# A change to a kernel

A Trainium2 kernel in Tile. Each change is traced through the code before it is run; then its result is given, and at the end why.

## The inputs

From the reference program:

~~~python
D_MODEL = 2048
BATCH = 1
SEQ = 512
DEPTH = 1
CONV_WIDTH = D_MODEL // 2
CONV_K = 3
HEAD_DIM = 128
ATTN_WIDTH = D_MODEL // 2
N_HEADS = ATTN_WIDTH // HEAD_DIM
D_FF = 4 * D_MODEL
BLOCK_Q = 128
EPS = 1e-6
SPLIT_SIZES = (CONV_WIDTH, CONV_WIDTH, CONV_WIDTH,
               ATTN_WIDTH, ATTN_WIDTH, ATTN_WIDTH,
               N_HEADS, D_MODEL, D_MODEL)
IN_COLS = sum(SPLIT_SIZES)
SPLIT_POINTS = tuple(int(v) for v in np.cumsum(SPLIT_SIZES)[:-1])
kernel_name = "hybrid_conv_fox_gated_block"
_drawn_inputs = setup_inputs
def setup_inputs(seed: int = 0) -> dict:
    key = jax.random.key(seed)
    ks = jax.random.split(key, 14)
    nrm = jax.random.normal
    x = nrm(ks[0], (BATCH, SEQ, D_MODEL), jnp.float32)
    g_mix = 1.0 + 0.02 * nrm(ks[1], (DEPTH, D_MODEL), jnp.float32)
    w_in = nrm(ks[2], (DEPTH, D_MODEL, IN_COLS), jnp.float32) * D_MODEL ** -0.5
    b_f = 2.0 + 0.5 * nrm(ks[3], (DEPTH, N_HEADS), jnp.float32)
    b_gate = 0.02 * nrm(ks[4], (DEPTH, 2 * D_MODEL), jnp.float32)
    conv_w = nrm(ks[5], (DEPTH, CONV_K, CONV_WIDTH), jnp.float32) * CONV_K ** -0.5
    w_conv_out = nrm(ks[6], (DEPTH, CONV_WIDTH, D_MODEL), jnp.float32) * CONV_WIDTH ** -0.5
    w_attn_out = nrm(ks[7], (DEPTH, ATTN_WIDTH, D_MODEL), jnp.float32) * ATTN_WIDTH ** -0.5
    w_mix_out = nrm(ks[8], (DEPTH, D_MODEL, D_MODEL), jnp.float32) * D_MODEL ** -0.5
    g_mlp = 1.0 + 0.02 * nrm(ks[9], (DEPTH, D_MODEL), jnp.float32)
    w_ff1 = nrm(ks[10], (DEPTH, D_MODEL, D_FF), jnp.float32) * D_MODEL ** -0.5
    w_ff2 = nrm(ks[11], (DEPTH, D_FF, D_MODEL), jnp.float32) * D_FF ** -0.5
    g_final = 1.0 + 0.02 * nrm(ks[12], (D_MODEL,), jnp.float32)
    return {"x": x, "g_mix": g_mix, "w_in": w_in, "b_f": b_f, "b_gate": b_gate,
            "conv_w": conv_w, "w_conv_out": w_conv_out, "w_attn_out": w_attn_out,
            "w_mix_out": w_mix_out, "g_mlp": g_mlp, "w_ff1": w_ff1, "w_ff2": w_ff2,
            "g_final": g_final}
def setup_inputs(seed=0):
    import zlib
    import numpy as np
    out = dict(_drawn_inputs(seed))
    spreads = {}
    factors = {'g_mix': 2.867, 'b_gate': 8.0, 'g_mlp': 11.716, 'g_final': 8.474}
    for name, (base, spread) in spreads.items():
        noise = np.random.default_rng([zlib.crc32(name.encode()), seed]).standard_normal(out[name].shape)
        drawn = base * np.exp(spread * noise) if base else spread * noise
        out[name] = __import__('jax').numpy.asarray(drawn.astype(out[name].dtype))
    for name, factor in factors.items():
        out[name] = (out[name] * factor).astype(out[name].dtype)
    return out
~~~

## The kernel

This version passes the check below.

~~~python
from contextlib import ExitStack
import concourse.bass as bass
import concourse.tile as tile
from concourse import mybir
from concourse._compat import with_exitstack
from concourse.masks import make_identity
F32 = mybir.dt.float32
F32R = mybir.dt.float32r
BF16 = mybir.dt.bfloat16
AF = mybir.ActivationFunctionType
ALU = mybir.AluOpType
AX = mybir.AxisListType
P = 128
S = 512
D = 2048
KT = D // P
NT = S // P
HS = S // 2
CW = D // 2
CT = CW // P
AW = D // 2
NH = AW // P
DFF = 4 * D
EPS = 1e-6
NEG = -1.0e30
COL_K, COL_Q = 3 * CW + AW, 3 * CW
COL_AV = 3 * CW + 2 * AW
COL_F = COL_AV + AW
COL_GC = COL_F + NH
COL_GA = COL_GC + D
VW = AW // 4
V1W = (AW // 2 + NH) // 2
QSCALE = float(P) ** -0.5
WBUF, SHIFT, PAD = 33 * 64, 16, 16
ORDER = ("A11", "A12", "S4", "S2", "S3", "S1", "A22")
PLACE = {"A11": 0, "A12": 1, "S4": 2, "S2": 3, "S1": 4, "S3": 5, "A22": 6}
@with_exitstack
def tile_hybrid_block(ctx: ExitStack, tc, x, g_mix, w_in, b_f, b_gate, conv_w, w_conv_out,
                      w_attn_out, w_mix_out, g_mlp, w_ff1, w_ff2, g_final, out):
    nc = tc.nc
    x, out = x[0], out[0]
    w_in, w_conv_out, w_attn_out, w_mix_out = w_in[0], w_conv_out[0], w_attn_out[0], w_mix_out[0]
    w_ff1, w_ff2 = w_ff1[0], w_ff2[0]
    const = ctx.enter_context(tc.tile_pool(name="const", bufs=1))
    stat = ctx.enter_context(tc.tile_pool(name="stat", bufs=2))
    main = ctx.enter_context(tc.tile_pool(name="main", bufs=1))
    pp = ExitStack()
    psum = pp.enter_context(tc.tile_pool(name="psum", bufs=1, space=bass.MemoryType.PSUM, reuse_waits="tile"))
    dram = ctx.enter_context(tc.tile_pool(name="dram", bufs=1, space=bass.MemoryType.DRAM))
    def phase(name):
        return tc.tile_pool(name=name, bufs=1, reuse_waits="tile")
    def bank(i, name):
        return psum.tile([P, S], F32, tag=f"p{i}", name=name)
    def pair(i, dt, name):
        return main.tile([P, 2, D], dt, tag=f"t{i}", name=name)
    def otile(shape, name, dt=F32):
        return main.tile(shape, dt, tag="o", name=name, bufs=5)
    v_d = dram.tile([NT, P, AW], F32, name="v_d")
    kq_d = dram.tile([2, NH, P, S], F32, name="kq_d")
    z_d = dram.tile([3, CT, P, S], F32, name="z_d")
    g_d = dram.tile([2, KT, P, S], F32, name="g_d")
    y_d = dram.tile([CT, P, S], F32, name="y_d")
    a_d = dram.tile([CT, P, S], F32, name="a_d")
    x1_d = dram.tile([NT, P, D], F32, name="x1_d")
    c_d = [dram.tile([P, 2, HS], F32, name=f"c_d{i}") for i in range(DFF // S)]
    s_d = [dram.tile([P, 7, 2, 4, HS], F32, name=f"s_d{i}") for i in range(DFF // 1024)]
    warm = const.tile([P, 1], F32, name="warm")
    nc.vector.memset(warm, 0.0)
    nc.scalar.activation(out=warm, in_=warm, func=AF.Square)
    ident = const.tile([P, P], F32, name="ident")
    make_identity(nc, ident)
    mhalf = const.tile([P, 1], F32, name="mhalf")
    nc.gpsimd.memset(mhalf, -0.5)
    NV = 4 * KT + 3 * CT
    cols = const.tile([P, NV], F32, name="cols")
    bf = const.tile([P, NH], F32, name="bf")
    fl = const.tile([P, NT, NH], F32, name="fl")
    gmixT, gmlpT = cols[:, 0:KT], cols[:, KT:2 * KT]
    bgT = cols[:, 2 * KT:4 * KT]
    cwT = cols[:, 4 * KT:]
    def split(src, hi, lo):
        nc.scalar.activation(out=hi, in_=src, func=AF.Copy)
        nc.vector.tensor_tensor(out=lo, in0=src, in1=hi.bitcast(F32), op=ALU.subtract)
    def sub(out, a, b):
        nc.vector.tensor_tensor(out=out, in0=a, in1=b, op=ALU.subtract)
    def add(out, a, b):
        nc.vector.tensor_tensor(out=out, in0=a, in1=b, op=ALU.add)
    def parts(shape, at=0):
        q, w = shape[1:]
        return tuple(main.tile([P, WBUF], F32R, tag=tag, name=tag, bufs=2)[:, at:at + q * w]
                     .rearrange("p (q c) -> p q c", q=q) for tag in ("th", "tl"))
    otile([P, 2, V1W], "lay")
    for i in range(4):
        main.tile([P, KT // 2, V1W], F32, tag=f"x{i}", name="lay")
    main.tile([P, PAD], F32, tag="pad", name="lay")
    parts([P, 4, S])
    for i in range(7):
        pair(i, F32, "lay")
    def mm_cols(ps, Sx, hi, lo, first):
        ps = ps[0].rearrange("p (j s) -> p j s", j=2)
        nq = hi.shape[1]
        for part in range(2):
            for q in range(nq):
                Sh, Sl = Sx(q)
                for j in range(2):
                    o, js = ps[:, j, :], slice(j * P, (j + 1) * P)
                    if part == 0:
                        nc.tensor.matmul(o, hi[:, q, js], Sh, start=first and q == 0 and j == 0, stop=False,
                                         skip_group_check=True)
                        nc.tensor.matmul(o, hi[:, q, js], Sl, start=False, stop=False, skip_group_check=True)
                    else:
                        nc.tensor.matmul(o, lo[:, q, js], Sh, start=False, stop=q == nq - 1, skip_group_check=True)
    def mm_rows(ps, Sx, hi, lo, first):
        nq, w = hi.shape[1], hi.shape[2]
        for b in range(2):
            o = ps[b][:, :w] if len(ps) == 2 else ps[0][:, b * w:(b + 1) * w]
            begin = first and (b == 0 or len(ps) == 2)
            ts = slice(b * P, (b + 1) * P)
            for part in range(2):
                for q in range(nq):
                    Sh, Sl = (e[:, ts] for e in Sx(q))
                    if part == 0:
                        nc.tensor.matmul(o, Sh, hi[:, q, :], start=begin and q == 0, stop=False, skip_group_check=True)
                        nc.tensor.matmul(o, Sl, hi[:, q, :], start=False, stop=False, skip_group_check=True)
                    else:
                        nc.tensor.matmul(o, Sh, lo[:, q, :], start=False, stop=q == nq - 1, skip_group_check=True)
    def moving(t):
        return lambda q: (t[:, 0, q, :], t[:, 1, q, :])
    free, later = [0, 1, 2, 3], []
    class Group:
        def __init__(self, view, c1, c2, w, ST, mm, banks, put, scale=1.0):
            self.view, self.cs, self.w, self.ST, self.mm, self.banks = view, (c1, c2), w, ST, mm, banks
            self.put, self.scale, self.at = put, scale, {}
        def load(self, i, j):
            t = main.tile([P, KT // 2, self.w], F32, tag=f"x{free[0]}", name=f"x{i}{j}")
            self.at[i, j] = free.pop(0)
            c = self.cs[j]
            src = self.view[:, c:c + self.w].rearrange("(q two p) c -> two p q c", two=2, p=P)
            nc.sync.dma_start(out=t, in_=src[i])
            return t
        def acc(self, which):
            return [bank(i, which) for i in self.banks["abcd".index(which)]]
        def run(self, ps, n, src, first):
            hi, lo = parts([P, KT // 2, self.w], SHIFT if self.w == HS else 0)
            split(src, hi, lo)
            self.mm(ps, self.ST(n), hi, lo, first)
        def snap(self, ps, scale=1.0):
            s = otile([P, 2, self.w], "o")
            if len(ps) == 1:
                nc.scalar.activation(out=s, in_=ps[0][:, :2 * self.w].rearrange("p (b c) -> p b c", b=2), func=AF.Copy,
                                     scale=scale)
            else:
                for b in range(2):
                    nc.scalar.activation(out=s[:, b, :], in_=ps[b][:, :self.w], func=AF.Copy, scale=scale)
            return s
        def plus(self, s, ps, scale=1.0):
            if len(ps) == 1:
                pairs = [(s, ps[0][:, :2 * self.w].rearrange("p (b c) -> p b c", b=2))]
            else:
                pairs = [(s[:, b, :], ps[b][:, :self.w]) for b in range(2)]
            for o, p in pairs:
                if scale == 1.0:
                    add(o, p, o)
                else:
                    nc.vector.scalar_tensor_tensor(out=o, in0=p, scalar=scale, in1=o, op0=ALU.mult, op1=ALU.add)
        def done(self, *ij):
            free.append(self.at.pop(ij))
        def head(self, keep=False):
            X = self.X = {}
            X[0, 0], X[1, 0] = self.load(0, 0), self.load(1, 0)
            self.a = self.acc("a")
            self.run(self.a, "A11", X[0, 0], True)
            s1 = self.snap(self.a)
            b = self.acc("b")
            self.run(b, "A12", X[1, 0], True)
            self.plus(s1, b)
            if not keep:
                self.done(0, 0)
                self.done(1, 0)
            self.put(0, 0, s1)
        def tail(self):
            if self.at:
                X = self.X
            else:
                X = {(i, 0): self.load(i, 0) for i in range(2)}
            X[0, 1], X[1, 1] = self.load(0, 1), self.load(1, 1)
            a = self.a
            c = self.acc("c")
            self.run(c, "S4", X[1, 1], True)
            while later:
                later.pop(0)()
            sub(X[0, 0], X[0, 1], X[0, 0])
            sub(X[0, 1], X[1, 1], X[0, 1])
            sub(X[1, 1], X[1, 1], X[0, 0])
            self.run(a, "S2", X[1, 1], False)
            sub(X[1, 0], X[1, 0], X[1, 1])
            self.done(1, 1)
            s2 = self.snap(a)
            d = self.acc("d")
            self.run(d, "S3", X[0, 1], True)
            self.done(0, 1)
            d1 = self.snap(d, self.scale)
            self.run(a, "S1", X[0, 0], False)
            self.done(0, 0)
            s4 = self.snap(a, self.scale)
            add(d1, d1, s4)
            self.put(1, 1, d1)
            self.plus(s4, c, self.scale)
            self.put(0, 1, s4)
            self.run(d, "A22", X[1, 0], False)
            self.done(1, 0)
            self.plus(s2, d)
            self.put(1, 0, s2)
    def eights(t, w=S):
        return tuple(t[:, e].rearrange("p (k s) -> p k s", s=w) for e in range(2))
    def wchunk(view, k0, c0, slot):
        raw = main.tile([P, 4, S], F32, tag=f"x{slot}", name="raw")
        nc.sync.dma_start(out=raw, in_=view[k0 * P:(k0 + 4) * P, c0:c0 + S].rearrange("(q p) c -> p q c", p=P))
        hi, lo = parts([P, 4, S])
        split(raw, hi, lo)
        return hi, lo
    turns = [0]
    def slot(slots):
        turns[0] += 1
        return slots[turns[0] % len(slots)]
    def gemm_t(view, kt, c0, act, banks, consume, slots=(0, 3, 2)):
        ps = [bank(i, "pt") for i in banks]
        for k0 in range(0, kt, 4):
            hi, lo = wchunk(view, k0, c0, slot(slots))
            for j in range(4):
                js = slice(j * P, (j + 1) * P)
                for q in range(4):
                    k = k0 + q
                    xh, xl = act(k)
                    nc.tensor.matmul(ps[j], hi[:, q, js], xh, start=k == 0, stop=False)
                    nc.tensor.matmul(ps[j], hi[:, q, js], xl, start=False, stop=False)
                    nc.tensor.matmul(ps[j], lo[:, q, js], xh, start=False, stop=k == kt - 1)
        for j in range(4):
            consume(j, ps[j])
    def mm3(ps, xh, xl, hi, lo, first, last):
        nc.tensor.matmul(ps, xh, hi, start=first, stop=False)
        nc.tensor.matmul(ps, xh, lo, start=False, stop=False)
        nc.tensor.matmul(ps, xl, hi, start=False, stop=last)
    def gemm_n(view, kt, c0, act, banks, consume, toks=range(NT), slots=(0, 3, 2), between={}):
        ps = {t: bank(i, "pn") for t, i in zip(toks, banks)}
        for k0 in range(0, kt, 4):
            hi, lo = wchunk(view, k0, c0, slot(slots))
            for t in toks:
                for q in range(4):
                    xh, xl = act(k0 + q, t)
                    mm3(ps[t], xh, xl, hi[:, q, :], lo[:, q, :], k0 + q == 0, k0 + q == kt - 1)
            between.get(k0 // 4, lambda: None)()
        for t in toks:
            consume(t, ps[t])
    def rstd_of(part):
        v = stat.tile([P, 1], F32, tag="v", name="v")
        nc.vector.tensor_reduce(out=v, in_=part, axis=AX.X, op=ALU.add)
        r = stat.tile([P, 1], F32, tag="r", name="r")
        nc.gpsimd.tensor_tensor(out=r, in0=v, in1=mhalf, op=ALU.pow)
        return r
    def square_part(src, part, junk):
        nc.scalar.activation(out=junk, in_=src, func=AF.Square, scale=D ** -0.5, accum_out=part)
    class Quarters:
        def __init__(self, ph, gT):
            self.gT = gT
            self.ST = {}
            for n in ("A11", "A12"):
                self.tiles(n)
            self.h1 = self.quad(pair(PLACE["S1"], F32, "h1"))
            self.h2 = self.quad(ph.tile([P, 2, D], F32, tag="h", name="h2"))
            self.H = {(0, 0): self.h1[:, 1], (1, 0): self.h1[:, 0], (0, 1): self.h2[:, 1], (1, 1): self.h2[:, 0]}
        def moving(self, n):
            return moving(self.ST[n])
        def quad(self, t):
            return t.rearrange("p e (q s) -> p e q s", q=KT // 2)
        def tiles(self, n):
            self.ST[n] = self.quad(pair(PLACE[n], F32R, n))
        def put(self, n, src, ts=slice(0, HS)):
            split(src[:, :, ts], self.ST[n][:, 0, :, ts], self.ST[n][:, 1, :, ts])
        def block(self, xt, part, t):
            r = rstd_of(part)
            i, ts = t // 2, slice(t % 2 * P, (t % 2 + 1) * P)
            dg = const.tile([P, P], F32, tag="dg", name="dg", bufs=2)
            nc.vector.tensor_scalar(out=dg, in0=ident, scalar1=r, scalar2=None, op0=ALU.mult)
            for c in range(4):
                pt = bank(6 + c % 2, "ptr")
                for k in range(4):
                    nc.tensor.matmul(pt[:, k * P:(k + 1) * P], xt[:, (4 * c + k) * P:(4 * c + k + 1) * P], dg,
                                     start=True, stop=True)
                p2 = pt.rearrange("p (q two b) -> p two q b", two=2, b=P)
                g2 = self.gT[:, 4 * c:4 * c + 4].rearrange("p (q two) -> p two q", two=2)
                for par in range(2):
                    nc.vector.tensor_tensor(out=self.H[i, par][:, 2 * c:2 * c + 2, ts], in0=p2[:, par],
                                            in1=g2[:, par].unsqueeze(2).to_broadcast([P, 2, P]), op=ALU.mult)
            if i == 0:
                self.put("A11", self.H[0, 0], ts)
                self.put("A12", self.H[0, 1], ts)
            else:
                self.put("A22", self.H[1, 1], ts)
        def sums(self):
            H = self.H
            add(H[1, 1], H[1, 0], H[1, 1])
            sub(H[1, 0], H[0, 0], H[1, 0])
            sub(H[0, 0], H[1, 1], H[0, 0])
            sub(H[0, 1], H[0, 1], H[0, 0])
            for n, h in (("S4", (0, 1)), ("S2", (0, 0)), ("S3", (1, 0)), ("S1", (1, 1))):
                self.tiles(n)
                self.put(n, H[h])
    ph = ExitStack()
    px = ph.enter_context(phase("px"))
    xin = []
    xp = [pair(2 + i, F32, "xn") for i in range(2)]
    for t in range(NT):
        h = xp[t // 2][:, t % 2]
        n = 4 if t == 0 else 2
        for i in range(n):
            nc.sync.dma_start(out=h[:, i * D // n:(i + 1) * D // n], in_=x[t * P:(t + 1) * P, i * D // n:(i + 1) * D // n])
        xin.append(h)
        if t == 0:
            rows = main.tile([NV, P], F32, tag="x3", name="rows")
            r0 = 0
            for src, n in ((g_mix[0], KT), (g_mlp[0], KT), (b_gate[0], 2 * KT)):
                nc.scalar.dma_start(out=rows[r0:r0 + n, :], in_=src.rearrange("(k p) -> k p", p=P))
                r0 += n
            nc.scalar.dma_start(out=rows[r0:r0 + 3 * CT, :], in_=conv_w[0].rearrange("j (k p) -> (j k) p", p=P))
            nc.scalar.dma_start(out=bf, in_=b_f.to_broadcast([P, NH]))
            pv = bank(7, "pv")
            nc.tensor.transpose(pv[:, :NV], rows, ident[:NV, :NV])
            nc.vector.tensor_copy(cols, pv[:, :NV])
    ss1 = const.tile([P, NT, 5], F32, name="ss1")
    nc.vector.memset(ss1[:, :, 4:5], EPS)
    Q1 = Quarters(px, gmixT)
    junk = pair(6, F32, "junk")[:, 1]
    def squares(t):
        for i in range(4):
            square_part(xin[t][:, i * S:(i + 1) * S], ss1[:, t, i:i + 1], junk[:, i * S:(i + 1) * S])
    for t in (0, 1):
        squares(t)
        Q1.block(xin[t], ss1[:, t, :], t)
    for t in (2, 3):
        squares(t)
    Q1.tiles("A22")
    for t in (2, 3):
        Q1.block(xin[t], ss1[:, t, :], t)
    def store_v(c0, w):
        def put(i, j, v):
            c = c0 + j * w
            n = min(w, AW - c)
            nc.sync.dma_start(out=v_d[2 * i:2 * i + 2, :, c:c + n].rearrange("t p c -> p t c"), in_=v[:, :, :n])
            if n < w:
                add(fl[:, 2 * i:2 * i + 2, :], v[:, :, n:], bf.unsqueeze(1).to_broadcast([P, 2, NH]))
        return put
    def store_kq(hp):
        def put(i, j, v):
            nc.sync.dma_start(out=kq_d[j, 2 * hp:2 * hp + 2, :, i * HS:(i + 1) * HS].rearrange("b p c -> p b c"), in_=v)
        return put
    cV = COL_AV + AW // 2
    gV1 = Group(w_in, cV, cV + V1W, V1W, Q1.moving, mm_rows, ((0, 1), (2, 3), (6, 7), (4, 5)), store_v(AW // 2, V1W))
    gV0 = Group(w_in, COL_AV, COL_AV + VW, VW, Q1.moving, mm_rows, ((4,), (3,), (6,), (7,)), store_v(0, VW))
    def kq(hp, banks):
        return Group(w_in, COL_K + hp * HS, COL_Q + hp * HS, HS, Q1.moving, mm_cols, banks, store_kq(hp), QSCALE)
    def steady(n):
        return ((2 + n % 2,), (3 - n % 2,), (0,), (1,))
    def whole(g):
        g.head(True)
        g.tail()
    heads = [gV0] + [kq(hp, ((a,), (3,), (6,), (7,))) for hp, a in enumerate((0, 1, 2, 5))]
    for g in heads:
        g.head()
    Q1.sums()
    ph.close()
    for g in heads:
        g.tail()
    whole(gV1)
    ph = ExitStack()
    pb = ph.enter_context(phase("pb"))
    def at(name, shape=None, dt=F32):
        return pb.tile(shape or [P, S], dt, tag="at", name=name, bufs=6)
    fa = const.tile([P, NT, NH], F32, name="fa")
    nc.scalar.activation(out=fa, in_=fl, func=AF.Abs)
    nc.scalar.activation(out=fa, in_=fa, func=AF.Exp, scale=-1.0)
    nc.scalar.activation(out=fa, in_=fa, func=AF.Ln, bias=1.0)
    lf = const.tile([P, NT, NH], F32, name="lf")
    nc.vector.tensor_scalar(out=lf, in0=fl, scalar1=0.0, scalar2=None, op0=ALU.min)
    nc.vector.tensor_tensor(out=lf, in0=lf, in1=fa, op=ALU.subtract)
    ut = at("ut")
    nc.gpsimd.memset(ut, 1.0)
    nc.gpsimd.affine_select(out=ut[:, :P], in_=ut[:, :P], compare_op=ALU.is_ge, fill=0.0, base=0,
                            pattern=[[1, P]], channel_multiplier=-1)
    pc = bank(4, "pc")
    for t in range(NT):
        nc.tensor.matmul(pc[:NH, t * P:], lf[:, t, :], ut[:, :S - t * P], start=(t == 0), stop=(t == NT - 1))
    ncT = at("ncT", [NH, S])
    nc.vector.tensor_scalar(out=ncT, in0=pc[:NH, :], scalar1=-1.0, scalar2=None, op0=ALU.mult)
    pcn = bank(5, "pcn")
    for t in range(NT):
        nc.tensor.transpose(pcn[:, t * NH:(t + 1) * NH], ncT[:, t * P:(t + 1) * P], ident[:NH, :NH])
    cn = const.tile([P, NT, NH], F32, name="cn")
    nc.vector.tensor_scalar(out=cn.rearrange("p t h -> p (t h)"), in0=pcn[:, :NT * NH], scalar1=-1.0, scalar2=None,
                            op0=ALU.mult)
    identb = const.tile([P, P], BF16, name="identb")
    nc.vector.tensor_copy(identb, ident)
    maskb = const.tile([P, P], BF16, name="maskb")
    nc.gpsimd.memset(maskb, 0.0)
    nc.gpsimd.affine_select(out=maskb, in_=maskb, compare_op=ALU.is_ge, fill=NEG, base=0,
                            pattern=[[-1, P]], channel_multiplier=1)
    cparts = pb.tile([96, S], BF16, name="cparts")
    nc.gpsimd.memset(cparts, 0.0)
    c1 = at("c1", [NH, S])
    nc.vector.tensor_copy(cparts[0:NH, :], ncT)
    nc.vector.tensor_tensor(out=c1, in0=ncT, in1=cparts[0:NH, :], op=ALU.subtract)
    nc.vector.tensor_copy(cparts[32:32 + NH, :], c1)
    c1b = at("c1b", [NH, S], BF16)
    nc.vector.tensor_copy(c1b, c1)
    c2 = at("c2", [NH, S])
    nc.vector.tensor_tensor(out=c2, in0=c1, in1=c1b, op=ALU.subtract)
    nc.vector.tensor_copy(cparts[64:64 + NH, :], c2)
    sel = pb.tile([96, NH, P], BF16, name="sel")
    nc.gpsimd.memset(sel, 0.0)
    for b in range(3):
        nc.vector.tensor_copy(sel[32 * b:32 * b + NH, :, :],
                              identb[0:NH, 0:NH].unsqueeze(2).to_broadcast([NH, NH, P]))
    mt = [0]
    def m1(name):
        mt[0] += 1
        return bank(4 + mt[0] % 4, name)
    def attend(h):
        kT, qT = at("kT"), at("qT")
        nc.sync.dma_start(out=kT, in_=kq_d[0, h])
        nc.sync.dma_start(out=qT, in_=kq_d[1, h])
        vv = at("vv", [P, NT, P])
        nc.sync.dma_start(out=vv, in_=v_d[:, :, h * P:(h + 1) * P].rearrange("t p c -> p t c"))
        o = bank(4, "o")
        for qi in range(NT):
            n = (qi + 1) * P
            qs = slice(qi * P, n)
            sc = bank(5 + 2 * (qi % 2), "sc")
            nc.tensor.matmul(sc[:, :n], qT[:, qs], kT[:, :n], start=True, stop=False)
            nc.tensor.matmul(sc[:, :n], sel[:, h, :], cparts[:, :n], start=False, stop=False)
            nc.tensor.matmul(sc[:, qs], identb, maskb, start=False, stop=True)
            nm = stat.tile([P, 1], F32, tag="nm", name="nm")
            nc.vector.tensor_reduce(out=nm, in_=sc[:, :n], axis=AX.X, op=ALU.max, negate=True)
            bias = stat.tile([P, 1], F32, tag="bias", name="bias")
            nc.vector.scalar_tensor_tensor(out=bias, in0=nm, scalar=cn[:, qi, h:h + 1], in1=cn[:, qi, h:h + 1],
                                           op0=ALU.subtract, op1=ALU.add)
            p = at("p")
            sm = stat.tile([P, 1], F32, tag="sm", name="sm")
            nc.scalar.activation(out=p[:, :n], in_=sc[:, :n], func=AF.Exp, bias=bias, accum_out=sm)
            rs = stat.tile([P, 1], F32, tag="rs", name="rs")
            nc.vector.reciprocal(out=rs, in_=sm)
            nc.vector.tensor_scalar(out=p[:, :n], in0=p[:, :n], scalar1=rs, scalar2=None, op0=ALU.mult)
            tp = bank(6, "tp")
            for ki in range(qi + 1):
                nc.tensor.transpose(tp[:, ki * P:(ki + 1) * P], p[:, ki * P:(ki + 1) * P], ident)
            pt = at("pt")
            nc.vector.tensor_copy(pt[:, :n], tp[:, :n])
            for ki in range(qi + 1):
                nc.tensor.matmul(o[:, qs], vv[:, ki, :], pt[:, ki * P:(ki + 1) * P], start=(ki == 0), stop=(ki == qi))
        ov = at("ov")
        nc.scalar.activation(out=ov, in_=o, func=AF.Copy)
        nc.sync.dma_start(out=a_d[h], in_=ov)
    def conv_job(f):
        cv, cc, cb = at("cv"), at("cc"), at("cb")
        for k, t in enumerate((cb, cc, cv)):
            nc.sync.dma_start(out=t, in_=z_d[k, f])
        u = at("u", [P, S + 2])
        nc.gpsimd.memset(u[:, 0:2], 0.0)
        nc.vector.tensor_tensor(out=u[:, 2:], in0=cv, in1=cc, op=ALU.mult)
        w = [cwT[:, i * CT + f:i * CT + f + 1] for i in range(3)]
        y = at("y")
        nc.vector.tensor_scalar(out=y, in0=u[:, 0:S], scalar1=w[0], scalar2=None, op0=ALU.mult)
        for i in (1, 2):
            nc.vector.scalar_tensor_tensor(out=y, in0=u[:, i:S + i], scalar=w[i], in1=y, op0=ALU.mult, op1=ALU.add)
        nc.vector.tensor_tensor(out=y, in0=cb, in1=y, op=ALU.mult)
        nc.sync.dma_start(out=y_d[f], in_=y)
    n = 0
    for g in (4, 2, 0, 5, 3, 1):
        def put_z(i, j, v, g=g):
            f = 4 * (g % 2) + 2 * j
            nc.sync.dma_start(out=z_d[g // 2, f:f + 2, :, i * HS:(i + 1) * HS].rearrange("b p c -> p b c"), in_=v)
        if n < NH // 2:
            for h in (2 * n, 2 * n + 1):
                attend(h)
        whole(Group(w_in, g * S, g * S + HS, HS, Q1.moving, mm_cols, steady(n), put_z))
        n += 1
    for f in range(CT):
        conv_job(f)
    for f in range(0, KT, 2):
        def put_g(i, j, v, f=f):
            for b in range(2):
                k = j * KT + f + b
                nc.scalar.activation(out=v[:, b, :], in_=v[:, b, :], func=AF.Sigmoid, bias=bgT[:, k:k + 1])
            nc.sync.dma_start(out=g_d[j, f:f + 2, :, i * HS:(i + 1) * HS].rearrange("b p c -> p b c"), in_=v)
        whole(Group(w_in, COL_GC + f * P, COL_GA + f * P, HS, Q1.moving, mm_cols, steady(n), put_g))
        n += 1
    def split_from(src, tags):
        r = []
        for i in range(2):
            hi, lo = eights(pair(tags[i], F32R, "act"))
            for k in range(4):
                raw = at("raw")
                nc.sync.dma_start(out=raw, in_=src[4 * i + k])
                split(raw, hi[:, k, :], lo[:, k, :])
            r.append((hi, lo))
        return lambda k: tuple(e[:, k % 4, :] for e in r[k // 4])
    yact = split_from(y_d, (0, 1))
    aact = split_from(a_d, (2, 3))
    ph.close()
    ph = ExitStack()
    pc_ = ph.enter_context(phase("pc"))
    M = {}
    M[0, 0], M[0, 1], M[1, 0] = (eights(pair(i, F32R, "m"), HS) for i in (4, 5, 6))
    M[1, 1] = eights(pc_.tile([P, 2, D], F32R, tag="h", name="m"), HS)
    for c in range(4):
        held = main.tile([P, 4, S], F32, tag="x1", name="held")
        def gate(k, j, c=c):
            t = otile([P, S], "gt")
            nc.sync.dma_start(out=t, in_=g_d[k, 4 * c + j])
            return t
        def cons_cv(j, ps, held=held, gate=gate):
            g = gate(0, j)
            nc.vector.tensor_tensor(out=held[:, j, :], in0=ps, in1=g, op=ALU.mult)
        def cons_at(j, ps, held=held, gate=gate, c=c):
            g = gate(1, j)
            nc.vector.tensor_tensor(out=g, in0=ps, in1=g, op=ALU.mult)
            add(g, g, held[:, j, :])
            k = 4 * c + j
            for p in range(2):
                hi, lo = M[p, k // 8]
                split(g[:, p * HS:(p + 1) * HS], hi[:, k % 8, :], lo[:, k % 8, :])
        gemm_t(w_conv_out, CT, c * S, yact, range(4), cons_cv)
        gemm_t(w_attn_out, CT, c * S, aact, range(4, 8), cons_at)
    ss2 = const.tile([P, NT, 5], F32, name="ss2")
    nc.vector.memset(ss2[:, :, 4:5], EPS)
    def rows_block(*at):
        t = main.tile([P, 2, 2, S], F32, tag="x1", name="x1")
        for e, (i, c) in enumerate(at):
            nc.gpsimd.dma_start(out=t[:, e], in_=x[i * HS:(i + 1) * HS, c * S:(c + 1) * S].rearrange(
                "(t p) c -> p t c", p=P))
            X1[i, c] = t[:, e]
    def mact(k, t):
        hi, lo = M[t // 2, k // 8]
        ts = slice(t % 2 * P, (t % 2 + 1) * P)
        return hi[:, k % 8, ts], lo[:, k % 8, ts]
    def add_into(c):
        def f(t, ps):
            xs = X1[t // 2, c][:, t % 2, :]
            add(xs, ps, xs)
            square_part(xs, ss2[:, t, c:c + 1], ps)
            if t % 2:
                i = t // 2
                nc.gpsimd.dma_start(out=x1_d[2 * i:2 * i + 2, :, c * S:(c + 1) * S].rearrange("t p c -> p t c"),
                                    in_=X1[i, c])
        return f
    class Blocks:
        def __init__(self):
            self.T, self.at, self.F = {}, {}, {}
            for c in (0, 1):
                self.piece(2 * c, [(n, c) for n in ("A11", "A12", "A22", "S1")])
                self.piece(2 * c + 1, [("S2", c), ("S4", c), ("S3", c), ("A22", c + 2)])
        def piece(self, k, names):
            t = main.tile([P, 4, 2, 2, HS], F32R, tag=f"t{k}", name="ST")
            self.T[k] = t
            for e, name in enumerate(names):
                self.at[name] = (k, e)
        def moving(self, n):
            def f(q):
                k, e = self.at[n, q // 2]
                return self.T[k][:, e, 0, q % 2, :], self.T[k][:, e, 1, q % 2, :]
            return f
        def put(self, name, c, src):
            k, e = self.at[name, c]
            split(src, self.T[k][:, e, 0], self.T[k][:, e, 1])
        def turn(self, i, c, banks=(6, 7)):
            self.F[i, c] = [bank(b, "ptr").rearrange("p (two s) -> p two s", two=2) for b in banks]
            for q, pt in enumerate(self.F[i, c]):
                for par in range(2):
                    k = 2 * q + par
                    for t in range(2):
                        nc.tensor.transpose(pt[:, par, t * P:(t + 1) * P], X1[i, c][:, t, k * P:(k + 1) * P], ident)
        def gained(self, i, c):
            up, down = otile([P, 2, HS], "up"), otile([P, 2, HS], "down")
            for q, pt in enumerate(self.F[i, c]):
                for par, o in enumerate((up, down)):
                    k = 4 * c + 2 * q + par
                    nc.scalar.activation(out=o[:, q, :], in_=pt[:, par, :], func=AF.Copy, scale=gmlpT[:, k:k + 1])
            self.F[i, c] = up, down
        def split_banks(self, c):
            for par, name in enumerate(("A11", "A12")):
                k, e = self.at[name, c]
                for q, pt in enumerate(self.F[0, c]):
                    hi, lo = (self.T[k][:, e, h, q, :] for h in range(2))
                    g = gmlpT[:, 4 * c + 2 * q + par:4 * c + 2 * q + par + 1]
                    nc.scalar.activation(out=hi, in_=pt[:, par, :], func=AF.Copy, scale=g)
                    nc.vector.scalar_tensor_tensor(out=lo, in0=pt[:, par, :], scalar=g, in1=hi.bitcast(F32), op0=ALU.mult,
                                                   op1=ALU.subtract)
        def split_first(self, c):
            self.put("A11", c, self.F[0, c][0])
            self.put("A12", c, self.F[0, c][1])
        def sums(self, c):
            (a11, a12), (a21, a22) = self.F[0, c], self.F[1, c]
            self.put("A22", c, a22)
            add(a22, a21, a22)
            self.put("S1", c, a22)
            sub(a21, a11, a21)
            self.put("S3", c, a21)
            sub(a11, a22, a11)
            self.put("S2", c, a11)
            sub(a12, a12, a11)
            self.put("S4", c, a12)
    X1 = {}
    rows_block((0, 0), (1, 0))
    gemm_n(w_mix_out, KT, 0, mact, range(4), add_into(0))
    rows_block((0, 1), (1, 1))
    Q2 = Blocks()
    def first(c):
        Q2.turn(0, c)
        Q2.gained(0, c)
        Q2.split_first(c)
    def second(c):
        Q2.turn(1, c)
        Q2.gained(1, c)
    gemm_n(w_mix_out, KT, S, mact, (4, 5, 0, 1), add_into(1), between={0: lambda: first(0), 1: lambda: second(0),
                                                                       2: lambda: Q2.sums(0)})
    rows_block((0, 2), (0, 3))
    gemm_n(w_mix_out, KT, 2 * S, mact, (2, 3), add_into(2), (0, 1),
           between={0: lambda: first(1), 1: lambda: second(1), 2: lambda: Q2.sums(1)})
    def first2():
        Q2.turn(0, 2)
        Q2.gained(0, 2)
    gemm_n(w_mix_out, KT, 3 * S, mact, (4, 5), add_into(3), (0, 1), between={0: first2})
    Q2.piece(4, [("A11", 2), ("A12", 2), ("A11", 3), ("A12", 3)])
    Q2.piece(5, [(n, 2) for n in ("S2", "S4", "S3", "S1")])
    def first3():
        Q2.turn(0, 3, (4, 5))
        rows_block((1, 2), (1, 3))
    gemm_n(w_mix_out, KT, 2 * S, mact, (0, 1), add_into(2), (2, 3),
           between={0: first3, 1: lambda: Q2.split_first(2), 2: lambda: Q2.split_banks(3)})
    def sums2():
        Q2.sums(2)
        Q2.gained(0, 3)
    gemm_n(w_mix_out, KT, 3 * S, mact, (2, 3), add_into(3), (2, 3), between={0: lambda: second(2), 1: sums2})
    Q2.piece(6, [(n, 3) for n in ("S2", "S4", "S3", "S1")])
    second(3)
    def factors():
        ms, r = (const.tile([P, NT], F32, name=n) for n in ("ms", "r4"))
        nc.vector.tensor_reduce(out=ms, in_=ss2, axis=AX.X, op=ALU.add)
        nc.gpsimd.tensor_tensor(out=r, in0=ms, in1=mhalf.to_broadcast([P, NT]), op=ALU.pow)
        ones = const.tile([P, P], F32, tag="dg", name="ones", bufs=2)
        nc.vector.memset(ones, 1.0 / S)
        pt = bank(6, "mean")
        nc.tensor.matmul(pt[:, :NT], ones, ms, start=True, stop=True)
        mean, common, back = (const.tile([P, 1], F32, name=n) for n in ("mean", "common", "back"))
        nc.vector.tensor_reduce(out=mean, in_=pt[:, :NT], axis=AX.X, op=ALU.add)
        nc.gpsimd.tensor_tensor(out=common, in0=mean, in1=mhalf, op=ALU.pow)
        nc.vector.reciprocal(out=back, in_=common)
        nc.vector.tensor_scalar(out=r, in0=r, scalar1=back, scalar2=None, op0=ALU.mult)
        nc.vector.tensor_tensor(out=r, in0=r, in1=r, op=ALU.mult)
        return common, r
    def put_u(g):
        quarters = {}
        def square(v, out):
            nc.scalar.activation(out=out, in_=v, func=AF.Square)
        def sums(j):
            r = pf.tile([P, 7, HS], F32, tag="r", name="r")
            if j == 0:
                nc.gpsimd.dma_start(out=r[:, 0:6:5], in_=c_d[g])
            else:
                square(quarters[0, j], r[:, 0:6:5])
            low = quarters[1, j]
            square(low[:, 1, :], r[:, 3, :])
            square(low[:, 0, :], low[:, 0, :])
            add(r[:, 4, :], low[:, 0, :], r[:, 3, :])
            sub(r[:, 1, :], r[:, 0, :], low[:, 0, :])
            sub(r[:, 2, :], r[:, 4, :], r[:, 0, :])
            sub(r[:, 6, :], r[:, 5, :], r[:, 2, :])
            h = pf.tile([P, 7, HS], F32R, tag="rh", name="rh")
            nc.scalar.activation(out=h, in_=r, func=AF.Copy)
            nc.vector.tensor_tensor(out=r, in0=r, in1=h.bitcast(F32), op=ALU.subtract)
            q = 2 * (g % 2) + j
            nc.gpsimd.dma_start(out=s_d[g // 2][:, :, 0, q, :], in_=h.bitcast(F32))
            nc.gpsimd.dma_start(out=s_d[g // 2][:, :, 1, q, :], in_=r)
        def put(i, j, v):
            nc.scalar.activation(out=v, in_=v, func=AF.Relu, scale=common)
            if (i, j) == (0, 0):
                square(v, v)
                nc.gpsimd.dma_start(out=c_d[g], in_=v)
                return
            quarters[i, j] = v
            if j == 0:
                later.append(lambda: sums(0))
            elif len(quarters) == 2:
                sums(1)
        return put
    def ff1(g, banks):
        return Group(w_ff1, g * S, g * S + HS, HS, Q2.moving, mm_cols, banks, put_u(g))
    ph.close()
    ph = ExitStack()
    pf = ph.enter_context(phase("pf"))
    n = turns[0] + 1
    free[:] = [(0, 3, 2)[(n + i) % 3] for i in range(3)] + [1]
    heads = [ff1(g, ((4 + g,), (0,), (1,), (7,))) for g in range(2)]
    common, turned = factors()
    heads[0].head(True)
    Q2.sums(3)
    heads[1].head()
    for g in heads:
        g.tail()
    US = ((4, ("A11", "S3")), (5, ("S2", "A22")), (6, ("S1", "A12")), (2, ("S4",)))
    def load_sums(seg, ks, ST):
        for k in ks:
            place, names = US[k]
            t = main.tile([P, 2, 2, 4, HS], F32R, tag=f"t{place}", name="us")
            nc.gpsimd.dma_start(out=t[:, :len(names)].bitcast(F32), in_=s_d[seg][:, 2 * k:2 * k + len(names)])
            for e, n in enumerate(names):
                ST[n] = moving(t[:, e])
    for g in range(2, DFF // S):
        group = ff1(g, ((2 + 2 * (g % 2),), (3,), (1,), (7,)))
        group.head(True)
        if g == DFF // S - 1:
            us0 = {}
            load_sums(0, (0,), us0)
        group.tail()
    load_sums(0, (1, 2, 3), us0)
    later.pop()()
    ph.close()
    pp.close()
    ph = ExitStack()
    pg = ph.enter_context(phase("pg"))
    pairs = ph.enter_context(tc.tile_pool(name="pairs", bufs=1, space=bass.MemoryType.PSUM, reuse_waits="tile"))
    xp = [pair(i, F32, "x1") for i in (0, 1)]
    x1 = [xp[t // 2][:, t % 2] for t in range(NT)]
    ss3 = const.tile([P, NT, 5], F32, name="ss3")
    nc.vector.memset(ss3[:, :, 4:5], EPS)
    NSEG, NW = DFF // 1024, 1024
    def finish(i, j, cg, ps):
        c = 2 * cg + j
        for e in range(2):
            t = 2 * i + e
            xs = x1[t][:, c * S:(c + 1) * S]
            nc.vector.scalar_tensor_tensor(out=xs, in0=ps[:, e], scalar=turned[:, t:t + 1], in1=xs, op0=ALU.mult, op1=ALU.add)
            square_part(xs, ss3[:, t, c:c + 1], otile([P, S], "junk"))
            if (i, c) != (0, 3):
                nc.vector.tensor_tensor(out=xs, in0=xs, in1=gf[:, c * S:(c + 1) * S], op=ALU.mult)
    def residual(i, j, cg):
        c = 2 * cg + j
        old = pg.tile([P, 2, S], F32, tag="old", name="old", bufs=2)
        nc.gpsimd.dma_start(out=old, in_=x1_d[2 * i:2 * i + 2, :, c * S:(c + 1) * S].rearrange("t p c -> p t c"))
        for e in range(2):
            t = 2 * i + e
            xs = x1[t][:, c * S:(c + 1) * S]
            nc.vector.scalar_tensor_tensor(out=xs, in0=xs, scalar=turned[:, t:t + 1], in1=old[:, e], op0=ALU.mult,
                                           op1=ALU.add)
    def banks2(i, name):
        return pairs.tile([P, 2, S], F32, tag=f"q{i}", name=name)
    def unit(seg, cg, ST):
        a, d = banks2(cg, "a"), banks2(1 - cg, "d")
        if seg == 0:
            kept[cg] = banks2(2 + cg, "b")
        b = kept[cg]
        X, at = {}, {}
        for i, j in ((0, 0), (0, 1), (1, 1), (1, 0)):
            at[i, j] = free.pop(0)
            t = main.tile([P, 4, S], F32, tag=f"x{at[i, j]}", name=f"y{i}{j}")
            c = NW * cg + S * j
            src = w_ff2[seg * 1024:(seg + 1) * 1024, c:c + S].rearrange("(q two p) c -> two p q c", two=2, p=P)
            nc.sync.dma_start(out=t, in_=src[i])
            X[i, j] = t
        def run(ps, n, src, first):
            hi, lo = parts([P, 4, S])
            split(src, hi, lo)
            mm_rows((ps[:, 0], ps[:, 1]), ST[n], hi, lo, first)
        last = seg == NSEG - 1
        begun = set()
        def into(i, j, ps, end=False):
            c = NW * cg + S * j
            xs = xp[i][:, :, c:c + S]
            if last and end:
                finish(i, j, cg, ps)
            elif seg == 0 and (i, j) not in begun:
                nc.scalar.activation(out=xs, in_=ps, func=AF.Copy)
            else:
                add(xs, ps, xs)
            begun.add((i, j))
        run(a, "A11", X[0, 0], True)
        sub(X[0, 0], X[0, 1], X[0, 0])
        sub(X[0, 1], X[1, 1], X[0, 1])
        into(0, 0, a)
        run(d, "S3", X[0, 1], True)
        free.append(at[0, 1])
        t2 = main.tile([P, 4, S], F32, tag="t3", name="t2")
        sub(t2, X[1, 1], X[0, 0])
        into(1, 1, d)
        run(a, "S2", t2, False)
        sub(t2, X[1, 0], t2)
        into(1, 0, a)
        if last:
            residual(1, 0, cg)
        run(d, "A22", t2, False)
        into(1, 0, d, True)
        if last:
            residual(1, 1, cg)
        run(a, "S1", X[0, 0], False)
        free.append(at[0, 0])
        into(1, 1, a, True)
        if last:
            residual(0, 0, cg)
        run(b, "A12", X[1, 0], seg == 0)
        free.append(at[1, 0])
        if last:
            into(0, 0, b, True)
            residual(0, 1, cg)
        run(a, "S4", X[1, 1], False)
        free.append(at[1, 1])
        into(0, 1, a, True)
    kept = {}
    for seg in range(NSEG):
        ST = us0
        if seg > 0:
            ST = {}
            load_sums(seg, range(4), ST)
        if seg == 1:
            gf = pg.tile([P, D], F32, tag="h", name="gf")
            nc.gpsimd.dma_start(out=gf, in_=g_final.partition_broadcast(P))
        for cg in range(2):
            unit(seg, cg, ST)
    for t in (2, 3, 0, 1):
        r = rstd_of(ss3[:, t, :])
        rows_t = slice(t * P, (t + 1) * P)
        xt = x1[t]
        nc.scalar.activation(out=xt[:, 0:S], in_=xt[:, 0:S], func=AF.Copy, scale=r)
        nc.sync.dma_start(out=out[rows_t, 0:S], in_=xt[:, 0:S])
        if t < 2:
            nc.vector.scalar_tensor_tensor(out=xt[:, 3 * S:], in0=xt[:, 3 * S:], scalar=r, in1=gf[:, 3 * S:],
                                           op0=ALU.mult, op1=ALU.mult)
        else:
            nc.vector.tensor_scalar(out=xt[:, 3 * S:], in0=xt[:, 3 * S:], scalar1=r, scalar2=None, op0=ALU.mult)
        nc.scalar.activation(out=xt[:, S:2 * S], in_=xt[:, S:2 * S], func=AF.Copy, scale=r)
        nc.scalar.dma_start(out=out[rows_t, S:2 * S], in_=xt[:, S:2 * S])
        nc.vector.tensor_scalar(out=xt[:, 2 * S:3 * S], in0=xt[:, 2 * S:3 * S], scalar1=r, scalar2=None, op0=ALU.mult)
        nc.sync.dma_start(out=out[rows_t, 2 * S:], in_=xt[:, 2 * S:])
    ph.close()
_INS = ['x', 'g_mix', 'w_in', 'b_f', 'b_gate', 'conv_w', 'w_conv_out', 'w_attn_out', 'w_mix_out', 'g_mlp',
        'w_ff1', 'w_ff2', 'g_final']
_OUTS = [((1, 512, 2048), 'float32')]
def kernel(**inputs):
    import numpy as _np
    import concourse.bacc as _bacc
    import concourse.tile as _tile
    from concourse import mybir as _mybir
    from concourse.bass_utils import run_bass_kernel_spmd as _run
    nc = _bacc.Bacc("TRN2", target_bir_lowering=False, num_devices=1)
    arrays, args = {}, []
    for name in _INS:
        a = _np.ascontiguousarray(inputs[name])
        arrays[f"in_{name}_dram"] = a
        args.append(nc.dram_tensor(f"in_{name}_dram", a.shape, _mybir.dt.from_np(a.dtype), kind="ExternalInput").ap())
    for i, (shape, dtype) in enumerate(_OUTS):
        dt = _mybir.dt.from_np(_np.dtype(dtype))
        args.append(nc.dram_tensor(f"out_{i}_dram", shape, dt, kind="ExternalOutput").ap())
    with _tile.TileContext(nc) as tc:
        tile_hybrid_block(tc, *args)
    r = _run(nc, [arrays], core_ids=[0])
    got = tuple(r.results[0][f"out_{i}_dram"] for i in range(len(_OUTS)))
    return got[0]
~~~

## The check

Each version is built for the chip and then run in the instruction-level simulator with its race detector on. The run must end, and the outputs must be finite and agree with the reference within bounds. A version can fail by a data race, a semaphore race, a deadlock, NaN or inf, wrong values, a read of memory that it has not written, or a refusal by the build. The simulator fills memory that was never written with NaN and refuses most reads of bytes that still belong to an earlier tile. Tile gives a tile its slot at its first write; tiles of one tag take their slots in the order in which the code first writes them, while other ready work may be reordered; a deadlock over slots is found when the kernel is built. The race detector takes semaphore waits and drains, with what follows from them, as order. Queue order serves between TensorE's matmuls and transposes, except in the row-tile case below; on another engine it does not order a compute instruction's write after an earlier compute instruction's read, whatever the distance. It also counts as data races, when nothing orders them, two engines on one PSUM bank and 32-partition quadrant, reads included; two matmuls from different row tiles of one tiling mode into one bank and quadrant; and two Pool instructions in which different Q7 cores both read or both write the same 16 partitions, the cores being counted from each operand's start partition. A wait on an engine's compute instruction covers its earlier compute instructions. Most reads of SBUF or PSUM bytes last written under another tensor's name are refused, padding included.

## Change 1, to the kernel above

~~~diff
--- before.py
+++ after.py
@@ -165,12 +165,13 @@
                     nc.vector.scalar_tensor_tensor(out=o, in0=p, scalar=scale, in1=o, op0=ALU.mult, op1=ALU.add)
         def done(self, *ij):
             free.append(self.at.pop(ij))
-        def head(self, keep=False):
+        def head(self, keep=False, between=lambda: None):
             X = self.X = {}
             X[0, 0], X[1, 0] = self.load(0, 0), self.load(1, 0)
             self.a = self.acc("a")
             self.run(self.a, "A11", X[0, 0], True)
             s1 = self.snap(self.a)
+            between()
             b = self.acc("b")
             self.run(b, "A12", X[1, 0], True)
             self.plus(s1, b)
@@ -641,22 +642,20 @@
         Q2.gained(0, 3)
     gemm_n(w_mix_out, KT, 3 * S, mact, (2, 3), add_into(3), (2, 3), between={0: lambda: second(2), 1: sums2})
     Q2.piece(6, [(n, 3) for n in ("S2", "S4", "S3", "S1")])
-    second(3)
-    def factors():
-        ms, r = (const.tile([P, NT], F32, name=n) for n in ("ms", "r4"))
+    def factors(common, r):
+        ms = const.tile([P, NT], F32, name="ms")
         nc.vector.tensor_reduce(out=ms, in_=ss2, axis=AX.X, op=ALU.add)
         nc.gpsimd.tensor_tensor(out=r, in0=ms, in1=mhalf.to_broadcast([P, NT]), op=ALU.pow)
         ones = const.tile([P, P], F32, tag="dg", name="ones", bufs=2)
         nc.vector.memset(ones, 1.0 / S)
         pt = bank(6, "mean")
         nc.tensor.matmul(pt[:, :NT], ones, ms, start=True, stop=True)
-        mean, common, back = (const.tile([P, 1], F32, name=n) for n in ("mean", "common", "back"))
+        mean, back = (const.tile([P, 1], F32, name=n) for n in ("mean", "back"))
         nc.vector.tensor_reduce(out=mean, in_=pt[:, :NT], axis=AX.X, op=ALU.add)
         nc.gpsimd.tensor_tensor(out=common, in0=mean, in1=mhalf, op=ALU.pow)
         nc.vector.reciprocal(out=back, in_=common)
         nc.vector.tensor_scalar(out=r, in0=r, scalar1=back, scalar2=None, op0=ALU.mult)
         nc.vector.tensor_tensor(out=r, in0=r, in1=r, op=ALU.mult)
-        return common, r
     def put_u(g):
         quarters = {}
         def square(v, out):
@@ -700,10 +699,12 @@
     n = turns[0] + 1
     free[:] = [(0, 3, 2)[(n + i) % 3] for i in range(3)] + [1]
     heads = [ff1(g, ((4 + g,), (0,), (1,), (7,))) for g in range(2)]
-    common, turned = factors()
-    heads[0].head(True)
-    Q2.sums(3)
-    heads[1].head()
+    common, turned = (const.tile([P, n], F32, name="factors") for n in (1, NT))
+    def rest():
+        second(3)
+        factors(common, turned)
+    heads[0].head(True, rest)
+    heads[1].head(False, lambda: Q2.sums(3))
     for g in heads:
         g.tail()
     US = ((4, ("A11", "S3")), (5, ("S2", "A22")), (6, ("S1", "A12")), (2, ("S4",)))
~~~

### Trace

1. The hunks in order.
- `head` gains a parameter `between`, called after `s1 = self.snap(self.a)` and before `b = self.acc("b")`.
- The free-standing `second(3)` (banks 6 and 7, two `o` tiles) goes away. `factors` takes `common, r` as arguments and itself creates in `const` only `ms`, `ones`, `mean` and `back`.
- The last hunk makes `common, turned` from a generator, `const.tile([P, n], F32, name="factors") for n in (1, NT)`: pool `const` (bufs=1), shapes [128,1] and [128,4], no `tag`. `rest()` runs `second(3)` and then `factors`, inside the head of group 0. `Q2.sums(3)` moves inside the head of group 1.

2. Is A11 of group 0 complete without `second(3)`? `run(self.a, "A11", ...)` reads `self.at["A11", c]` for c = 0..3. c = 0 and 1 come from `split_first(0)` and `split_first(1)`, c = 2 from `split_first(2)`, and c = 3 from `split_banks(3)`, all in the `gemm_n` calls above. A12 comes from the same four calls. `second(3)` only makes F[1,3], which feeds `sums(3)`: A22, S1, S3, S2, S4. Closed: neither head product needs it.

3. PSUM banks. Group 0 accumulates "a" in bank 4 and group 1 in bank 5. The last earlier users of 4 and 5 are `turn(0, 3, (4, 5))`, read by `split_banks(3)` and by `gained(0, 3)` in `sums2`, both before the head. `second(3)` takes tiles of tags p6 and p7, after those of `second(2)`, which `gained(1, 2)` reads. `gained(1, 3)` reads the new ones, then `bank(6, "mean")` follows in p6. "b" of group 0 is bank 0, whose earlier tile was consumed by `add_into(2)`. Tile orders each reuse by release, and no group's open accumulation shares a bank with these, since "a" stays alone in bank 4. Closed.

4. Does the later `second(3)` still find X1[1,3]? That block sits in tag x1, from `rows_block((1, 2), (1, 3))`. `free` becomes a permutation of 0, 3, 2 followed by 1. Group 0 pops the first two, never 1, and keeps them (`head(True)`). Group 1 pops the third and then 1. Its load into x1 is first written after `rest()` in code order, and the transposes in `turn(1, 3)` wait on no load of group 1. So x1 is released by those transposes and the `x1_d` stores. No cycle there.

5. Tag `o`, 5 slots. `gained(0, 3)` holds two. The group 0 snap takes a third, and `gained(1, 3)` a fourth and fifth. `put(0, 0, s1)` squares and stores to `c_d[0]`, which ends s1, so one slot comes free. Group 1's snap is the sixth tile and precedes `sums(3)` in the code. If it gets the slot of s1 of group 0, it proceeds. If it had to take the slot of an F[0,3] tile, `sums(3)` would release that, and `sums(3)` asks for no `o` tile and does not depend on the snap. However, s1 of group 0 is only released after `put`, which reads `common`: `activation(out=v, ..., scale=common)`. That makes the write of `common` matter, taken up in step 7.

6. Names and closures. `put` inside `put_u` looks up `common` when called; the first call is at the end of group 0's head, after `rest()`. The `n` inside the generator is its own. `turned` is read in `finish` and `residual`, far later. Python raises nothing here. Operand legality in `factors` is as before: Pool `pow` on SBUF tiles, PSUM read by VectorE only.

7. Which slots do `common` and `turned` get? Neither call gives a tag, and both give `name="factors"` in `const`, which has bufs=1. Question: do untagged tiles take their tag from their name? The passing `factors` had `ms, r = (const.tile([P, NT], F32, name=n) for n in ("ms", "r4"))`. There `r` is written by an instruction that reads `ms`, so with one slot for both, that instruction would wait for a release that depends on itself. The version passes, so those two had distinct tags. They came from one expression and differ only in `name`. The `c_d` and `s_d` lists, with `name=f"c_d{i}"` in a bufs=1 pool, are consistent with the same thing. The name therefore supplies the tag, and two tiles both named "factors" share one tag and one slot, sized to the larger. Repeated names in themselves are not refused: "lay" and "o" recur under explicit tags.

8. Run the first writes by hand. A slot is given at first write, not at `const.tile`.
- `nc.gpsimd.tensor_tensor(out=r, in0=ms, ...)` is the first write of either tile, so `turned` (as `r`) takes the only "factors" slot.
- The matmul into "mean", then `tensor_reduce(out=mean, ...)`, need neither.
- `nc.gpsimd.tensor_tensor(out=common, in0=mean, ...)` is the first write of `common`, and needs that slot. The slot is free only once every accessor of `turned` has finished.
- The accessors of `turned` include `tensor_scalar(out=r, in0=r, scalar1=back, ...)`, and `back` comes from `reciprocal(out=back, in_=common)`.
So `common` waits for `turned` to be released, and `turned` cannot be released before an instruction that reads a value made from `common`. That is a cycle.

9. Could the order be saved by reordering? Tiles of one tag are first written in code order, so `turned` comes first. Even with `common` first, the release of `common` would wait for every `put_u` Relu up to g = 15, while `r`, written before them, is not read until `residual` in the last segment. That order might have run, but the code writes `r` first. Further accessors of `turned` in `residual` and `finish`, downstream of every Relu with `scale=common`, close the same cycle again. No schedule breaks it.

10. Remaining places, briefly. `Q2.sums(3)` now lies between group 1's two products; it writes S1 to S4 of c = 3 and `("A22", 3)`, which only the tails read. `sums(3)` also reads F[0,3] and F[1,3], both made by then. Growth in `const` is nil or slightly negative. No race appears in these moves, since every operand is a tracked tile.

11. Weighing. The moves of `second(3)` and `sums(3)` close on data, banks and x-slots. The shared name "factors" in a one-buffer pool gives a circular wait on every schedule, met when slots are assigned at build, before any value is computed. The remaining doubt is whether the name really becomes the tag; the passing generator over distinct names supports it. The forecast is a deadlock over slots, reported by the build.

Verdict before the run: it deadlocks (chance of passing: 7 in 100).

### Result

The version deadlocked.

~~~text
DeadlockException: Deadlock detected!
Tile factors_11631 (needed by I-11718, InstTensorTensor from kernel.py::655) is waiting for a slot of tag 'factors' (without tag= or offset=, a tile's tag is its name) of pool 'const' (bufs=1); all of that tag's slots are held by factors_11632.
Tile o_12334 (needed by I-12335, InstActivation from kernel.py::150) is waiting for a slot of tag 'o' (without tag= or offset=, a tile's tag is its name) of pool 'main' (bufs=5); all of that tag's slots are held by o_11690, o_11836, o_12022, o_12077, o_12131.
Tile th_12521 (needed by I-12523, InstActivation from kernel.py::82) is waiting for a slot of tag 'th' (without tag= or offset=, a tile's tag is its name) of pool 'main' (bufs=2); all of that tag's slots are held by th_12391, th_12462.
Tile x10_12942 (needed by I-12943, InstDMACopy from kernel.py::139) is waiting for a slot of tag 'x1' of pool 'main' (bufs=1); all of that tag's slots are held by x01_12632.
Tile x01_13056 (needed by I-13057, InstDMACopy from kernel.py::139) is waiting for a slot of tag 'x0' of pool 'main' (bufs=1); all of that tag's slots are held by x00_12516.
Tile x11_13058 (needed by I-13059, InstDMACopy from kernel.py::139) is waiting for a slot of tag 'x2' of pool 'main' (bufs=1); all of that tag's slots are held by x10_12518.
Tile x00_12940 (needed by I-12941, InstDMACopy from kernel.py::139) is waiting for a slot of tag 'x3' of pool 'main' (bufs=1); all of that tag's slots are held by x11_12634.
If the tiles on a line above must be live at the same time, raise bufs= for their tag or give some of them another tag.
  line 862, in kernel: with _tile.TileContext(nc) as tc:
~~~

## Trying a fix

Step 7 found the shared tag and step 8 the cycle. The message agrees: factors_11631 is `common`, needed at line 655 by the Pool `pow`; factors_11632 is `turned`, holding the only slot of 'factors' in 'const' (bufs=1). Each tile needs its own name.

~~~diff
--- before.py
+++ after.py
@@ -700,5 +700,5 @@
     free[:] = [(0, 3, 2)[(n + i) % 3] for i in range(3)] + [1]
     heads = [ff1(g, ((4 + g,), (0,), (1,), (7,))) for g in range(2)]
-    common, turned = (const.tile([P, n], F32, name="factors") for n in (1, NT))
+    common, turned = (const.tile([P, n], F32, name=f"factors{n}") for n in (1, NT))
     def rest():
         second(3)
~~~

The names factors1 and factors4 give two slots, so neither tile waits for the other. `const` then has the same five factor tiles as the passing kernel. The other waiting lines follow from `common`: the five held `o` tiles carry the snap's name, none is an up or down tile, so `sums(3)` had already released those. The moves of `second(3)` and `sums(3)` keep their dependencies tracked. A fault hidden behind the deadlock remains possible but unlikely. Chance of passing: 93 in 100.

The patched version passed the check.

The run confirms that two names cure the deadlock; the patched version was not run on a chip. It adds no order and gives up nothing: `second(3)` and `factors` stay inside the first head, and `Q2.sums(3)` inside the second. These moves passed together. The code shows no other pair of untagged tiles sharing a name in this way that needs mending.

## Why change 1 failed

The deciding rule stands in the message: without `tag=` or `offset=`, a tile's tag is its name, and the tag 'factors' in `const` (bufs=1) has one slot. Two untagged tiles of one name there, with no larger `bufs=` of their own, must therefore live one after the other, while `factors` needs both at once. In the original kernel the names `r4` and `common` protected the same chain by giving each tile its own tag.

On a chip. The build stops while the instructions are being ordered, so no program exists and nothing reaches a chip.

The trace in hindsight. Step 8 decided it, resting on step 7's inference that the name serves as the tag; the message confirms that rule in words. Step 9 has one false aside: `r` "is not read until `residual` in the last segment". `factors` itself reads it earlier, in `tensor_scalar(out=r, in0=r, ...)` and in the squaring `tensor_tensor` after it. The cycle stands regardless. Step 5 left open which slot the snap of group 1 takes; the patched version passed with `Q2.sums(3)` inside the head, so that placement does not block.

To carry over. When separate tile calls are folded into a generator or loop, check that no tag has more tiles alive at the same time than its `bufs=`, counting a tile without `tag=` or `offset=` under its name. In a bufs=1 SBUF or PSUM pool each such tile needs its own tag, or a larger `bufs=` on the shared one. Then follow the first writes to see whether the first holder's later accesses depend on the tile that waits.
